# A change to a kernel

A Trainium2 kernel in raw Bass. Each change is traced through the code before it is run; then its result is given, and at the end why.

## The inputs

From the reference program:

~~~python
D_MODEL = 2048
BATCH = 1
SEQ = 256
DEPTH = 2
CHUNK = 64
Q_BLOCK = 128
HEAD_DIM = 128
EPS = 1e-6
NEG = -1e30
A_HEADS = D_MODEL // (2 * HEAD_DIM)
A_LEFT_CHUNKS = 8
A_BAND = (A_LEFT_CHUNKS + 1) * CHUNK
A_REL_CLIP = 128
B_HEADS = D_MODEL // (4 * HEAD_DIM)
B_V_DIM = 2 * HEAD_DIM
C_HEADS = D_MODEL // HEAD_DIM
C_LATENT = D_MODEL // 8
IDX_HEADS = 8
IDX_DIM = 64
IDX_TOPK = 256
T5_BUCKETS = 32
T5_MAX_DIST = 128
T5_HEADS = B_HEADS + C_HEADS
D_FF = ((8 * D_MODEL + 3 * 256 - 1) // (3 * 256)) * 256
A_W = A_HEADS * HEAD_DIM
B_QK_W = B_HEADS * 2 * HEAD_DIM
B_V_W = B_HEADS * B_V_DIM
EVEN_PROJ = 3 * A_W + 2 * B_QK_W + B_V_W
EVEN_MIX = A_W + B_V_W
C_Q_W = C_HEADS * HEAD_DIM
ODD_PROJ = C_Q_W + C_LATENT + IDX_HEADS * IDX_DIM + IDX_DIM + IDX_HEADS
N_EVEN = (DEPTH + 1) // 2
N_ODD = DEPTH // 2
DEPTH_2 = 1
D_MIX = D_MODEL
C_CONV = D_MIX // 2
HEAD_DIM_2 = 64
N_HEADS = (D_MIX - C_CONV) // HEAD_DIM_2
N_KV = 2
GROUP = N_HEADS // N_KV
CONV_WIDTH = 31
def setup_inputs(seed=0):
    out = dict(first_inputs(seed))
    for name, value in second_inputs(seed + 1).items():
        if name != "x":
            out[name + "_2"] = value
    return out
def setup_inputs(seed=0):
    import zlib
    import numpy as np
    out = dict(_drawn_inputs(seed))
    spreads = {}
    factors = {'ffn_norm': 3.153,
     'final_norm': 5.817,
     'b_subln': 3.859,
     'c_kv_norm': 8.0,
     'b_in_2': 8.0,
     'conv_b_2': 25.689,
     'conv_ln_g_2': 3.733,
     'conv_ln_b_2': 29.855,
     'sinks_2': 26.337,
     'b_out_2': 27.392,
     'ln_b_2': 2.885}
    for name, (base, spread) in spreads.items():
        noise = np.random.default_rng([zlib.crc32(name.encode()), seed]).standard_normal(out[name].shape)
        drawn = base * np.exp(spread * noise) if base else spread * noise
        out[name] = __import__('jax').numpy.asarray(drawn.astype(out[name].dtype))
    for name, factor in factors.items():
        out[name] = (out[name] * factor).astype(out[name].dtype)
    return out
~~~

## The kernel

This version passes the check below. Parts that the changes do not touch are left out, as marked.

~~~python
import numpy as np
import concourse.bass as bass
from concourse import mybir
F32, F32R = mybir.dt.float32, mybir.dt.float32r
ACT, ALU = mybir.ActivationFunctionType, mybir.AluOpType
P = 128
D, S, FF = 2048, 256, 5632
KT, FT = D // P, FF // P
NEG = -1e30
LOWEST = -3e38
EPS, LN_EPS = 1e-6, 1e-5
HD = 128
# ... lines 13 to 25 left out
class Seg:
# ... lines 27 to 34 left out
    def first(self, k):
# ... lines 36 to 38 left out
    def group(self, i, k):
        return self.gb + k + self.G * i
    def end(self, i, k):
        return self.ub + self.first(k + 1) + self.U * i
def build(nc, a):
# ... lines 44 to 54 left out
    hs = sb("hs", [P, KT, 2, S], F32R)
# ... lines 56 to 103 left out
    turnb = at("turnb", [P, 4, S], F32, off[0] - 6144)
# ... lines 105 to 124 left out
    PS = nc.alloc_psum_tensor("PS", [P, 2, 512], F32)
# ... lines 126 to 128 left out
    per_use = {"n": {"sq": 8, "D": 6, "A": 2, "hi": 16, "lo": 16, "T": 4},
# ... lines 130 to 155 left out
    s_hi, s_lo = sem("hi"), sem("lo")
    s_mm = sem("mm")
    s_cross, s_drain = sem("cross"), sem("drain")
    def hi(e, u, j):
# ... lines 160 to 163 left out
    def lo(e, u, j):
# ... lines 165 to 167 left out
    def load(e, seg, i, j, src, wide=0):
# ... lines 169 to 178 left out
    def mul_T(e, bank, j, k0, rhs, first, last, tiles=(0, 1)):
        w = ws[j % RING]
        for kk in range(UK):
            for c in tiles:
                wh, wl = (w[:, kk, h, c * P:(c + 1) * P] for h in (0, 1))
                both = rhs[:, k0 + kk].rearrange("p h s -> p (h s)")
                st, end = first and kk == 0, last and kk == UK - 1
# ... lines 186 to 191 left out
    def mul_N(e, bank, j, k0, lhs, first, last):
        w = ws[j % RING]
        for kk in range(UK):
            for b in (0, 1):
                xh, xl = (lhs[:, k0 + kk, h, b * P:(b + 1) * P] for h in (0, 1))
                for n, (x_, h) in enumerate(((xh, 0), (xh, 1), (xl, 0))):
                    ins = e.matmul(PG[:, bank + b, 0:UC], x_, w[:, kk, h, :], start=first and kk == 0 and n == 0,
                                   stop=last and kk == UK - 1 and n == 2)
        return ins
    def mul_W(e, j, k0, lhs, first, last, out, ready=lambda kk: None):
        w = ws[j % RING].rearrange("p (k m) h c -> p k m h c", m=2)
        for kk in (0, 1):
            ready(kk)
            for b in (0, 1):
                xh, xl = (lhs[:, k0 + kk, h, b * P:(b + 1) * P] for h in (0, 1))
                for n, (x_, h) in enumerate(((xh, 0), (xh, 1), (xl, 0))):
                    ins = e.matmul(out[:, b, :], x_, w[:, kk, :, h, :], start=first and kk == 0 and n == 0, stop=last and kk == 1 and n == 2)
        return ins
    def group_pe(e, seg, i, k, mul, hooks={}, h_wait=None, free=None, in_halves=False):
        n = seg.groups[k]
        if free:
            free()
        else:
            e.wait_ge(s_drain, seg.group(i, k) + 1)
        for j in range(n):
            jj = seg.first(k) + j
            if not (in_halves and j == 0):
                e.wait_ge(s_lo, seg.unit(i, jj) + RING + 1)
            if h_wait:
                h_wait(j)
            mul(e, seg.banks[k], jj, j, j == 0, j == n - 1).then_inc(s_mm, 1)
            if j in hooks:
                hooks[j]()
    def group_side(e, seg, i, k, split, drain, hooks={}, more=True):
        n = seg.groups[k]
        for j in range(n):
            jj = seg.first(k) + j
            if ("early", j) in hooks:
                hooks["early", j]()
            late = ("late", j) in hooks
            if j == n - 1 and not late:
                drain(i)
            if more:
                split(e, seg.unit(i, jj) + AHEAD, jj)
            if late:
                hooks["late", j]()
                drain(i)
            if j in hooks:
                hooks[j]()
    def T_mul(rhs):
        return lambda e, bank, jj, j, first, last: mul_T(e, bank, jj, UK * j, rhs, first, last)
    def N_mul(lhs):
        return lambda e, bank, jj, j, first, last: mul_N(e, bank, jj, UK * j, lhs, first, last)
    def W_mul(lhs):
        return lambda e, bank, jj, j, first, last: mul_W(e, jj, 2 * j, lhs, first, last, PG[:, bank:bank + 2])
# ... lines 247 to 256 left out
    gD1 = Seg(1, [22] * 4, [0, 2, 0, 2])
# ... lines 258 to 265 left out
    in_two = [sg.ub + 8 * g + j for sg, p in ((gA, "A"), (gBs, "B")) for g, kind in enumerate(order_of[p]) if kind == "X" for j in range(8)]
# ... lines 267 to 290 left out
    def stream(seg, source, unroll=False, begun=0, wide=0):
        def sp(e):
            def body(i, first=False, last=False):
                for k, n in enumerate(seg.groups):
                    for j in range(n):
                        if not (first and seg.first(k) + j < begun):
                            load(e, seg, i, seg.first(k) + j, source(i, k, j), wide)
# ... lines 298 to 305 left out
    def crossing(e, seg, i, k, m=2):
# ... lines 307 to 309 left out
    def scaled_drain(e, seg, i, k, dst, crossed, n, scale=1.0):
# ... lines 311 to 317 left out
    def x_load(e, c, part=slice(0, QT), name=""):
        at_ = slice(c * QT + part.start, c * QT + part.stop)
# ... lines 320 to 358 left out
    def setup_dve(e):
        rise(e, "dve")
        e.sem_inc(s_drain, 2)
# ... lines 362 to 371 left out
        lo(e, 1, 1)
        slice_lo(e, 0, (2, 3))
        lo(e, 2, 2)
        slice_lo(e, 1)
        lo(e, 3, 3)
        lines_first(e)
    def slice_lo(e, c, tiles=range(4)):
        hs_lo(e, "n0", 0, c, lambda t: stage(2 * c + t // 2)[:, t % 2, :], tiles)
    def slice_hi(e, c, tiles=range(4)):
        hs_hi(e, "n0", 0, c, lambda t: stage(2 * c + t // 2)[:, t % 2, :], tiles)
    def lines_first(e):
# ... lines 383 to 388 left out
        for b, n0 in enumerate(T5_STARTS):
            n1 = T5_STARTS[b + 1] if b < 15 else 256
            e.tensor_copy(lineB[:, P + n0:P + n1], tab[:, b:b + 1].to_broadcast([20, n1 - n0])).then_inc(sem("lines"), 1)
    def lines_second(e):
        w(e, "tabD", 3)
        for b, n0 in enumerate(T5_STARTS):
# ... lines 395 to 422 left out
    def setup_act(e):
        rise(e, "act")
        def table(part, n, at_row, src, name):
            e.dma_start(rows[at_row:at_row + n, part, :], src.rearrange("(t p) -> t p", p=P)).then_inc(sem(name), 16)
# ... lines 427 to 444 left out
        hi(e, 1, 1)
        slice_hi(e, 0, (2, 3))
        hi(e, 2, 2)
        squares(e, "n0", 0)
        slice_hi(e, 1)
        hi(e, 3, 3)
# ... lines 451 to 454 left out
    turned = PS[:].rearrange("p m (t s) -> p (m t) s", t=2)
    junk = cross[:, 0].rearrange("p a s -> p (a s)")
    def squares(e, p, g):
        for b in (0, 1):
            w(e, p + "sq", 2 * g + b)
            e.activation(junk, xr[:, b, 512 * g:512 * (g + 1)], ACT.Square, accum_out=ss[:, b, g:g + 1]).then_inc(sem(p + "sq"), 1)
    def hs_hi(e, p, gain, g, src, tiles=range(4)):
        for t in tiles:
            n = 4 * g + t
            w(e, p + "T", 2 * g + t // 2 + 1 if p == "n0" else g + 1)
            e.activation(hs[:, n, 0, :], src(t), ACT.Copy, scale=gains[:, gain, n:n + 1]).then_inc(sem(p + "hi"), 1)
    def hs_lo(e, p, gain, g, src, tiles=range(4)):
        for t in tiles:
            n = 4 * g + t
            w(e, p + "hi", 4 * g + 2 * (t // 2) + 2)
            e.scalar_tensor_tensor(hs[:, n, 1, :], src(t), gains[:, gain, n:n + 1], hs[:, n, 0, :].bitcast(F32), ALU.mult, ALU.subtract).then_inc(sem(p + "lo"), 1)
    def rows_turn(e, p, g, seg):
        e.wait_ge(s_drain, seg.group(0, g) + 3)
        w(e, p + "lo", 4 * g)
        for t in range(4):
            for b in (0, 1):
                n = 4 * g + t
                ins = e.transpose(turned[:, t, b * P:(b + 1) * P], xr[:, b, n * P:(n + 1) * P], ident[:])
        ins.then_inc(sem(p + "T"), 1)
    def turn_block(e, src, n):
        r, c = 32 * (n // 4), 32 * (n % 4)
        blocks_in = src[r:r + 32].rearrange("p b (t c) -> p b t c", c=P)[:, :, :, c:c + 32]
        blocks_out = turnb[c:c + 32].rearrange("p t (b s) -> p b t s", s=P)[:, :, :, r:r + 32]
        return e.transpose(blocks_out, blocks_in)
    def rows_blocks(e, p, g, part):
        if part[0] == 0:
            w(e, p + "lo", 4 * g)
        for n in part:
# ... lines 488 to 499 stand in the diff
        for r in (2 * c + n for n in part):
            w(e, "xload0a" if r == 0 else f"xload{c}", 32)
            for t in (0, 1):
                for b in (0, 1):
                    ins = e.transpose(stage(r)[:, t, b * P:(b + 1) * P], xr[:, b, (2 * r + t) * P:(2 * r + t + 1) * P], ident[:])
            ins.then_inc(sem("n0T"), 1)
    def keep_busy(e, n):
        for _ in range(n):
            e.transpose(PO[:, 1, 384:512], ident[:], ident[:])
    def setup_pe(e):
        rise(e, "pe")
        e.sem_inc(s_mm, RING)
        w(e, "id", 3)
        keep_busy(e, 10)
        w(e, "rowsA", 16)
        e.transpose(PO[:, 0, 0:KT], rows[0:KT, 0, :], ident[0:KT, 0:KT]).then_inc(sem("tabT"), 1)
        keep_busy(e, 7)
        x_pe(e, 0, (0,))
        keep_busy(e, 8)
    def tables_pe(e):
        w(e, "rowsB", 176)
        e.transpose(PO[:, 0, KT:5 * KT], rows[0:4 * KT, 1, :], ident[0:4 * KT, 0:4 * KT])
        e.transpose(PO[:, 0, 128:202], rows[0:74, 2, :], ident[0:74, 0:74]).then_inc(sem("tabT"), 1)
        w(e, "rowsC", 64)
        for t in range(4):
            ins = e.transpose(PO[:, 1, t * P:(t + 1) * P], nat[:, t, :], ident[:])
        ins.then_inc(sem("tabT"), 1)
    def rstd_a(e, p, src, n, eps, i=0):
        e.tensor_scalar(na[:], src, 1.0 / n, eps, ALU.mult, ALU.add).then_inc(sem(p + "D"), 1)
    def rstd_act(e, p, i=0):
        w(e, p + "D", 5 * i + 1)
# ... lines 531 to 533 left out
    def rstd_b(e, p, i=0):
# ... lines 535 to 539 left out
        for c, f in enumerate(steps):
# ... lines 541 to 547 left out
    def norm_first(e, p):
        w(e, p + "sq", 8)
        e.reduce_sum(tot, ss, axis=mybir.AxisListType.X).then_inc(sem(p + "D"), 1)
        w(e, p + "D", 1)
        e.tensor_scalar(na[:, 0:2], tot, 1.0 / D, EPS, ALU.mult, ALU.add).then_inc(sem(p + "D"), 1)
    def norm_act(e, p):
        w(e, p + "D", 2)
        e.activation(nt[:, 0:2], na[:, 0:2], ACT.Ln).then_inc(sem(p + "A"), 1)
        w(e, p + "A", 1)
        e.activation(ny[:, 0:2], nt[:, 0:2], ACT.Exp, scale=-0.5).then_inc(sem(p + "A"), 1)
    def norm_second(e, p):
        a_, y_, t_ = na[:, 0:2], ny[:, 0:2], nt[:, 0:2]
        w(e, p + "A", 2)
        e.tensor_tensor(t_, a_, y_, ALU.mult).then_inc(sem(p + "D"), 1)
        w(e, p + "D", 3)
        e.tensor_tensor(t_, t_, y_, ALU.mult).then_inc(sem(p + "D"), 1)
        w(e, p + "D", 4)
        e.tensor_scalar(t_, t_, -0.5, 1.5, ALU.mult, ALU.add).then_inc(sem(p + "D"), 1)
        w(e, p + "D", 5)
        e.tensor_tensor(rnT, y_, t_, ALU.mult).then_inc(sem(p + "D"), 1)
        w(e, p + "D", 6)
# ... lines 569 to 580 left out
    def residual(seg, W, lhs, p, gain, unit_wait, pe_hooks={}, act_hooks={}, dve_hooks={}, free=None):
        each = 4 if seg.groups[0] == 8 else 2
        def pe(e):
            for g in range(4):
                group_pe(e, seg, 0, g, W_mul(lhs), {} if g else hooked(e, pe_hooks), unit_wait(e), (lambda: free(e)) if free and g == 0 else None)
        def act(e):
            for g in range(4):
                group_side(e, seg, 0, g, hi, lambda _: None, {16 // each: lambda: rows_hi(e, p, g - 1, gain)} if g else hooked(e, act_hooks))
                e.wait_ge(s_drain, seg.group(0, g) + 3)
                squares(e, p, g)
        def dve(e):
            for g in range(4):
                def drain(_):
                    e.wait_ge(s_mm, seg.end(0, g) + RING)
                    xx = xr[:, :, 512 * g:512 * (g + 1)]
                    q = seg.banks[g]
                    e.tensor_tensor(xx, xx, PG[:, q:q + 2, :], ALU.add).then_inc(s_drain, 1)
                hk = {j: (lambda j=j: rows_blocks(e, p, g - 1, range(each * j, each * (j + 1)))) for j in range(16 // each)}
                hk[16 // each + 1] = lambda: rows_lo(e, p, g - 1, gain)
                group_side(e, seg, 0, g, lo, drain, hk if g else hooked(e, dve_hooks))
        phase(sp=stream(seg, lambda i, k, j: wide_cols(W, j, k * 2 * UC), wide=1), pe=pe, act=act, dve=dve)
    def ffn(p, seg, segd, l, before_seg, norm, own, pn, gain):
        sil = cross[:].rearrange("p a b s -> p a (b s)")
        nat_f = qst[:].rearrange("p a b s -> p a (b s)")
        gates, ups = (PG[:, q:q + 2] for q in seg.banks)
        last = seg.n - 1
        cross_before = {"f0": 0, "f1": 31}[p]
        def gate_free(e, i):
            e.wait_ge(s_cross, cross_before + i + 1)
        def turn(e, i, j):
            if j == 0:
                w(e, p + "u", i + 1)
                w(e, p + "f", i)
            for n in (2 * j, 2 * j + 1):
                ins = turn_block(e, nat_f, n)
            if j == 7:
                ins.then_inc(sem(p + "T"), 1)
        def turn_hi(e, i):
            w(e, p + "T", i + 1)
            e.activation(fs[:, bass.ds(4 * i, 4), 0, :], turnb[:], ACT.Copy).then_inc(sem(p + "fh"), 1)
        def turn_lo(e, i):
            w(e, p + "fh", i + 1)
            e.tensor_tensor(fs[:, bass.ds(4 * i, 4), 1, :], turnb[:], fs[:, bass.ds(4 * i, 4), 0, :].bitcast(F32), ALU.subtract).then_inc(sem(p + "f"), 1)
# ... lines 624 to 631 stand in the diff
        def act(e):
            def body(i, first, last):
                def silu(i):
                    if first:
                        w(e, norm + "D", 6)
                    w(e, p + "u", i)
                    e.wait_ge(s_mm, seg.end(i, 0) + RING)
# ... lines 639 to 645 stand in the diff
            def body(i, first, last):
                def up(i):
                    w(e, p + "T", i)
                    e.wait_ge(s_mm, seg.end(i, 1) + RING)
                    gate_free(e, i)
                    for b in (0, 1):
                        ins = e.scalar_tensor_tensor(nat_f[:, b], ups[:, b, :], rnT[:, b:b + 1], sil[:, b], ALU.mult, ALU.mult)
                        if b == 0:
                            ins.then_inc(s_drain, 1)
# ... lines 655 to 661 stand in the diff
        residual(segd, a["w_down"][l], fs, pn, gain, lambda e: (lambda j: w(e, p + "f", j // 2 + 1)),
                 {}, {8: lambda e: turn_hi(e, last), 9: lambda e: e.preload_act_table_set(LOG_EXP)},
                 {**{j: (lambda e, j=j: turn(e, last, j)) for j in range(8)}, 9: lambda e: turn_lo(e, last)},
                 free=lambda e: gate_free(e, last))
    def scores(e, p, j, q, k, deps=lambda: None):
        deps()
        w(e, p + "pT", j)
        for h in (0, 1):
            e.matmul(PS[:, h, 0:S], q(h, 1), k(h), start=True, stop=True)
            ins = e.matmul(PS[:, h, S:384], q(h, 0), k(h)[:, 0:P], start=True, stop=True)
        ins.then_inc(sem(p + "S"), 1)
    def maxima(e, p, j, m1, m0, init=lambda h: LOWEST, tables=lambda: None):
        tables()
        w(e, p + "S", j + 1)
        w(e, p + "T", j)
        w(e, p + "mw", j)
        n = 130 + "ABCD".index(p)
        e.memset(small[:, n:n + 1], 0.0).then_inc(sem(p + "mw"), 1)
        for h in (0, 1):
            for c, (src, m) in enumerate(((slice(0, S), m1(h)), (slice(S, 384), m0(h)))):
                e.tensor_tensor_reduce(out=ts[:, h, src], in0=PS[:, h, src], in1=m, scale=1.0, scalar=init(h), op0=ALU.add,
                                       op1=ALU.max, accum_out=mx[:, 2 * h + c:2 * h + c + 1]).then_inc(sem(p + "mx"), 1)
        w(e, p + "mx", 4 * j + 4)
        e.tensor_scalar(nmx, mx, -1.0, None, ALU.mult).then_inc(sem(p + "nm"), 1)
    def exps(e, p, j):
        w(e, p + "nm", j + 1)
        for h in (0, 1):
            for c, src in enumerate((slice(0, S), slice(S, 384))):
                n = 2 * h + c
                e.activation(ts[:, h, src], ts[:, h, src], ACT.Exp, bias=nmx[:, n:n + 1], accum_out=sm[:, n:n + 1]).then_inc(sem(p + "e"), 1)
    def norms(e, p, j):
        w(e, p + "e", 4 * j + 4)
        e.reciprocal(rs, sm).then_inc(sem(p + "r"), 1)
        w(e, p + "r", j + 1)
        for h in (0, 1):
            for c, src in enumerate((slice(0, S), slice(S, 384))):
# ... lines 698 to 724 left out
    def even(seg, p, c0):
# ... lines 726 to 732 left out
        def turn_pair(e, pp, j, part):
            x = number(pp, j)
            if part[0] == 0:
                g = [n for n, kind in enumerate(order_of[pp]) if kind == "X"][j]
                e.wait_ge(s_drain, (gA if pp == "A" else gBs).group(0, g) + 3)
            for n in part:
# ... lines 739 to 742 left out
            if part[-1] == 15:
# ... lines 744 to 753 left out
        def soft(e, pp, j):
# ... lines 755 to 760 left out
            for c, src in enumerate((slice(0, S), slice(S, 384))):
# ... lines 762 to 764 left out
            for c, src in enumerate((slice(0, S), slice(S, 384))):
# ... lines 766 to 768 left out
        def V_(e, pp, j):
            sg = gA if pp == "A" else gBs
            e.wait_ge(s_drain, sg.group(0, at_v[pp][j // 2]) + 3)
# ... lines 772 to 808 left out
        def start_hooks(name, e):
            return {k: hooked(e, v) for k, v in {
                "pe": {0: {0: lambda e: x_pe(e, 1), 1: lambda e: (x_pe(e, 2), tables_pe(e)), 3: lambda e: x_pe(e, 3)}, 1: {1: lam_pe}},
                "act": {0: {0: lambda e: squares(e, "n0", 1), 1: lambda e: slice_hi(e, 2), 2: lambda e: squares(e, "n0", 2), 3: lambda e: slice_hi(e, 3),
                            4: lambda e: squares(e, "n0", 3), 5: lambda e: norm_act(e, "n0")}, 1: {2: lam_act}},
                "dve": {0: {1: lambda e: slice_lo(e, 2), 2: lines_second, 3: lambda e: slice_lo(e, 3), 4: lambda e: norm_first(e, "n0"), 5: lambda e: (norm_second(e, "n0"), root_scale(e))},
                        1: {3: lam_dve}}}[name].items()}
        def put(at, g, u, d, f, early=False):
            g, u = g + (u + d) // 8, (u + d) % 8
            u = ("early", u) if early else u
            at[g, u] = (lambda f0=at[g, u]: (f0(), f())) if (g, u) in at else f
        def pair_steps(name, e, at, pp, j, g):
# ... lines 821 to 832 left out
            else:
                for n in range(4):
                    at_g, at_u = (g, n - 1) if n else (g - 1, 7)
                    if at_g >= 0:
                        put(at, at_g, at_u, 0, lambda n=n: turn_pair(e, pp, j, range(4 * n, 4 * n + 4)), early=True)
                put(at, g, 4, 1, lambda: max_(e, pp, j), early=True)
# ... lines 839 to 841 left out
        def norm_steps(name, e, at, j, g, u, later):
# ... lines 843 to 849 left out
            else:
                put(at, g, u, 3, lambda: b_a(e, j), early=True)
                put(at, g, u, 4 + later, lambda: b_on(e, j))
                put(at, g, u, 5 + later, lambda: b_lo(e, j))
        def steps(name, e):
            at = {}
            if not is_b:
                for g, v in start_hooks(name, e).items():
                    at.update({(g, j): f for j, f in v.items()})
                for j, g in enumerate((1, 3, 4)):
                    pair_steps(name, e, at, "A", j, g)
                if name == "dve":
                    put(at, 5, 7, 0, lambda: turn_pair(e, "A", 3, range(4)), early=True)
# ... lines 863 to 866 left out
            for j, g in enumerate((1, 2, 4, 5)):
                pair_steps(name, e, at, "B", j, g)
            return at
        def run(name):
            def f(e):
                at = steps(name, e)
                for g, kind in enumerate(order_of[p]):
                    first = g == 0
                    hk = {j: f_ for (g_, j), f_ in at.items() if g_ == g}
                    if name == "pe":
                        if first and not is_b:
                            def ready(j, kk):
                                if j == 0:
                                    if kk:
                                        x_pe(e, 0, (1,))
                                    e.wait_ge(s_lo if kk else sem("half_lo"), RING + 1 if kk else 1)
                                w(e, "n0lo", 2 * j + kk + 1)
                            def by_tile(e, bank, jj, j, f_, l_):
                                return mul_W(e, jj, 2 * j, hs, f_, l_, PG[:, bank:bank + 2], lambda kk: ready(j, kk))
                            group_pe(e, seg, 0, 0, by_tile, hk, in_halves=True)
                        else:
                            group_pe(e, seg, 0, g, W_mul(hs), hk)
                    elif name == "act":
                        def drain(_):
                            e.wait_ge(s_mm, seg.end(0, g) + RING)
                            pairs_seen = number(p, order_of[p][:g].count("X"))
                            if kind == "X":
                                e.wait_ge(sem("rq"), 1)
                                w(e, "qkT", pairs_seen - 1)
                            for b in (0, 1):
                                out = natqk[:, pairs_seen % 2, b, :] if kind == "X" else vab[:, order_of[p][:g].count("V"), b, :]
                                ins = e.activation(out, PG[:, seg.banks[g] + b, :], ACT.Copy, scale=(column if kind == "X" else rnT)[:, b:b + 1])
                            ins.then_inc(s_drain, 1)
                        group_side(e, seg, 0, g, hi, drain, hk)
                    else:
                        group_side(e, seg, 0, g, lo, lambda _: None, hk)
# ... lines 903 to 919 left out
        def weights(e):
            for g, kind in enumerate(order_of[p]):
# ... lines 922 to 928 left out
        return {"S": S_, "max": max_, "T": T_, "soft": soft, "pt": pt_, "V": V_, "sq": b_sq, "st": b_st, "a": b_a, "on": b_on, "hi": b_hi, "lo": b_lo}
    even(gA, "A", 0)
    f = even(gBs, "B", 3072)
    residual(gEO, a["even_w_out"][0], os_, "n1", 2, lambda e: (lambda j: w(e, "Bos", 2 * j - 6) if j > 3 else w(e, "Aos", j + 1)),
             {0: lambda e: (f["T"](e, "B", 3), f["V"](e, "B", 2)), 1: lambda e: (f["st"](e, 2), f["V"](e, "B", 3)), 2: lambda e: f["st"](e, 3)},
             {0: lambda e: (f["sq"](e, 2), f["pt"](e, "B", 3)), 1: lambda e: (f["sq"](e, 3), rstd_act(e, "B", 2)), 2: lambda e: (f["hi"](e, 2), rstd_act(e, "B", 3)),
              4: lambda e: f["hi"](e, 3)},
             {("early", 1): lambda e: f["a"](e, 2), 1: lambda e: f["on"](e, 2), ("early", 2): lambda e: f["a"](e, 3), 2: lambda e: f["lo"](e, 2),
              3: lambda e: (f["on"](e, 3), f["lo"](e, 3))})
    ffn("f0", gF0, gD0, 0, gEO, "n1", 2, "n2", 1)
# ... lines 939 to 954 left out
    def score(e, h):
        w(e, "kic", 2)
        e.wait_ge(s_drain, gI.group(0, 2 + h // 4) + 3)
# ... lines 958 to 962 left out
        ins.then_inc(sem("is"), 1)
# ... lines 964 to 968 left out
    def add(e, h):
# ... lines 970 to 973 left out
        for c, src in enumerate((slice(0, S), slice(S, 384))):
            wc = wi[:, 8 * (1 - c) + h:8 * (1 - c) + h + 1]
            e.scalar_tensor_tensor(sc[:, src], ts[:, h % 2, src], wc, sc[:, src], ALU.mult, ALU.add).then_inc(sem("isum"), 1)
    def top(e, r):
        if r == 0:
            w(e, "isum", 16)
        for c, src in enumerate((slice(0, S), slice(S, 384))):
            w(e, "tk", 4 * r)
            e.max(out=top8[:, 8 * c:8 * c + 8], in_=sc[:, src]).then_inc(sem("tk"), 1)
        for c, src in enumerate((slice(0, S), slice(S, 384))):
# ... lines 984 to 991 left out
    def idx_pe(e):
        def sel():
            e.wait_ge(s_drain, gI.group(0, 0) + 3)
# ... lines 995 to 999 left out
        group_pe(e, gI, 0, 0, lambda e, buf, jj, j, f, l: mul_T(e, buf, jj, UK * j, hs, f, l, tiles=(0,)),
                 {0: lambda: rows_turn(e, "n2", 3, gD0)}, h_wait=lambda j: w(e, "n2lo", 4 * j + 4))
        group_pe(e, gI, 0, 1, T_mul(hs), {0: lambda: spread_pe(e, "n2"), 1: sel})
        group_pe(e, gI, 0, 2, T_mul(hs), {1: lambda: cst_pe(e)})
        group_pe(e, gI, 0, 3, T_mul(hs), {1: lambda: score(e, 0), 3: lambda: score(e, 2)})
    def idx_act(e):
# ... lines 1006 to 1009 left out
        def square_c():
            e.wait_ge(s_drain, gI.group(0, 1) + 3)
# ... lines 1012 to 1016 left out
        for k in range(4):
            hk = ({("early", 0): lambda: rows_hi(e, "n2", 3, 1), 0: lambda: norm_act(e, "n2")}, {2: kic}, {0: square_c, 2: lambda: rstd_act(e, "c"), 3: c_hi}, {1: lambda: (relu(e, 0), relu(e, 1)), 3: lambda: (relu(e, 2), relu(e, 3))})[k]
# ... lines 1019 to 1022 left out
            group_side(e, gI, 0, k, hi, over, hk)
    def idx_dve(e):
# ... lines 1025 to 1044 left out
        for k in range(4):
            hk = ({("early", 0): lambda: (norm_first(e, "n2"), rows_lo(e, "n2", 3, 1)), 0: lambda: (norm_second(e, "n2"), spread_diag(e, "n2"))}, {0: clear}, {1: c_mean, 2: c_norm},
                  {0: c_lo, 1: lambda: (add(e, 0), add(e, 1)), 2: lambda: block_c(e), 3: lambda: (add(e, 2), add(e, 3))})[k]
            def drain(_):
                if k == 0:
                    spread_copy(e, "n2")
                scaled_drain(e, gI, 0, k, dst[k], 11, k).then_inc(s_drain, 1)
            group_side(e, gI, 0, k, lo, drain, hk)
# ... lines 1053 to 1066 left out
    def u_pe(e):
        def keys(e, bank, jj, j, first, last):
            wk = ws[jj]
            for h in range(4):
                for t in (0, 1):
                    wh, wl = (wk[:, h, m, t * P:(t + 1) * P] for m in (0, 1))
                    xh, xl = (cs[:, t, m, :] for m in (0, 1))
                    for n, (w_, x_) in enumerate(((wh, xh), (wh, xl), (wl, xh))):
                        ins = e.matmul(PG[:, bank + h // 2, (h % 2) * S:(h % 2 + 1) * S], w_, x_, start=t == 0 and n == 0, stop=t == 1 and n == 2)
            return ins
        def values(e, buf, jj, j, first, last):
            wv = ws[jj]
            for b in (0, 1):
                for t in (0, 1):
                    c = slice(t * P, (t + 1) * P)
                    for n, (x_, w_) in enumerate(((0, 0), (0, 1), (1, 0))):
                        ins = e.matmul(PO[:, b, :], cs[:, t, x_, b * P:(b + 1) * P], wv[:, :, w_, c], start=t == 0 and n == 0, stop=t == 1 and n == 2)
            return ins
        def body(i, *_):
            for k in range(4):
                group_pe(e, gU, i, k, values if k % 2 else keys, {0: lambda: score(e, 4 + k)} if i == 0 and k % 2 == 0 else {}, h_wait=lambda j: w(e, "cs", 2))
# ... lines 1088 to 1091 left out
    def u_act(e):
        def body(i, *_):
            for k in range(4):
# ... lines 1095 to 1100 left out
                group_side(e, gU, i, k, hi, drain, {0: lambda: (relu(e, 4 + k), relu(e, 5 + k))} if i == 0 and k % 2 == 0 else {})
        body(0)
        body(1)
    def u_dve(e):
        def body(i, *_):
            for k in range(4):
                def drain(i):
# ... lines 1108 to 1114 left out
                    e.sem_inc(s_drain, 1)
                group_side(e, gU, i, k, lo, drain, {0: lambda: top(e, k)} if i else {0: lambda: (add(e, 4 + k), add(e, 5 + k))} if k % 2 == 0 else {})
# ... lines 1117 to 1120 left out
    def c_S(e, j, par):
        scores(e, "C", j, lambda h, b: qst[:, par, h, b * P:(b + 1) * P], lambda h: kC[:, bass.ds(2 * j + h, 1), :][:, 0, :],
               lambda: e.wait_ge(s_drain, gQ.gb + j + 3))
# ... lines 1124 to 1129 left out
    def c_pool(e):
        w(e, "sel", 2)
        def prepare(j, par):
            w(e, "Cmx", 4 * j)
            for c, (m, s_) in enumerate(((slice(0, S), slice(0, S)), (slice(0, P), slice(S, 384)))):
# ... lines 1135 to 1139 left out
            e.wait_ge(s_drain, gU.group(1, 3) + 3)
            e.tensor_copy(vs[par][:], vC[:, :, bass.ds(UC * j, UC)]).then_inc(sem("Cvs"), 1)
        e.wait_ge(s_drain, gU.group(1, 3) + 3)
# ... lines 1143 to 1146 left out
    def c_hooks(name, e, j, par):
# ... lines 1148 to 1156 left out
        return {("early", 1) if prev is None else 1: lambda: c_max(e, j), ("early", 3): lambda: norms(e, "C", j),
                3: lambda: prev is None or out_lo(e, "C", prev, 2 * prev)}
    def c_run(name):
        def f(e):
            def body(i, first, last):
                for k in (0, 1):
                    j = 2 * i + k - 1
                    hk = c_hooks(name, e, None if first and k == 0 else j, 1 - k)
                    if first and k == 0 and name == "dve":
                        hk = {n: (lambda n=n: (top(e, 4 + n), selection(e) if n == 3 else None)) for n in range(4)}
                    if name == "pe":
                        group_pe(e, gQ, i, k, T_mul(hs), hk)
                    elif name == "act":
                        group_side(e, gQ, i, k, hi, lambda i: crossing(e, gQ, i, k), hk)
                    else:
                        group_side(e, gQ, i, k, lo, lambda i: scaled_drain(e, gQ, i, k, qst[:, k], 19, 4 + 2 * i + k, SCALE).then_inc(s_drain, 1), hk)
            loop(e, 4, body, peel_first=True)
            if name == "pe":
                flips(e, "C", 6)
            elif name == "act":
                flipped(e, "C", 6)
        return f
    phase(sp=stream(gQ, lambda i, k, j: cols(Wo, j, 512 * i + UC * k)), pe=c_run("pe"), act=c_run("act"), dve=c_run("dve"), pool=c_pool)
    residual(gOO, a["odd_w_out"][0], os_, "n3", 3, lambda e: (lambda j: w(e, "Cos", j + 1)),
             {0: lambda e: (c_S(e, 7, 1), c_V(e, 6, 0)), 3: lambda e: flips(e, "C", 7), 4: lambda e: c_V(e, 7, 1)},
             {0: lambda e: out_hi(e, "C", 6, 12), ("early", 1): lambda e: exps(e, "C", 7), 3: lambda e: flipped(e, "C", 7), 4: lambda e: out_hi(e, "C", 7, 14)},
             {0: lambda e: c_max(e, 7), 1: lambda e: out_lo(e, "C", 6, 12), ("early", 2): lambda e: norms(e, "C", 7), ("early", 5): lambda e: out_lo(e, "C", 7, 14)})
    ffn("f1", gF1, gD1, 1, gOO, "n3", 3, "n4", 4)
    W2 = a["w_in_2"][0]
    nat_c = qst[:].rearrange("p a b s -> p a (b s)")
    def convw_dve(e):
        w(e, "bv", 80)
        for c in range(0, P, 32):
            ins = e.transpose(convw[c:c + 32], cwn[:].rearrange("p (t c) -> p t c", c=P)[:, :, c:c + 32])
        ins.then_inc(sem("cw"), 1)
    def prepare2_pool(e):
        e.wait_ge(s_mm, gD1.end(0, 3) + RING)
# ... lines 1194 to 1210 left out
    def rows_out(e, seg, g, m):
        w(e, "gT", 2 * m)
        e.wait_ge(s_mm, seg.end(0, g) + RING)
        e.wait_ge(s_drain, seg.group(0, g) + 2)
# ... lines 1215 to 1217 left out
        ins.then_inc(s_drain, 1)
    def turn_half(e, seg, g, m, h, dst, seen):
        e.wait_ge(s_drain, seg.group(0, g) + 3)
# ... lines 1221 to 1263 left out
        w(e, "cw", 1)
        w(e, "hc", n // 2 + 1)
        w(e, "cv", TAP * (n - 1))
        e.activation(cacc[:, n, :], hc[:, n, 0:S], ACT.Identity, scale=convw[:, n, 0:1], bias=cb[:, n:n + 1]).then_inc(sem("ci"), 1)
        e.activation(cacc2[:, n % 2, :], hc[:, n, 1:1 + S], ACT.Copy, scale=convw[:, n, 1:2]).then_inc(sem("ci"), 1)
    def start_at(e, name, g, j):
        if (name, g, j) in begins:
            tap_start(e, begins[name, g, j])
    def cv_turn(e, i):
        w(e, "n4lo", 16)
        for h in (0, 1):
            turn_half(e, gCv, i, i, h, PSB[h], 2 * i)
    def cv_out(e, i):
        w(e, "p2", 3)
        half_out(e, i, 0, PSB[0], hc[:, 2 * i:2 * i + 2, CONV_W - 1:], bin2[:, 2 * i:2 * i + 2])
        w(e, "hc", i)
        half_out(e, i, 1, PSB[1], kst, bin2[:, 8 + 2 * i:10 + 2 * i], ACT.Sigmoid)
    def cv_mul(e, i):
        w(e, "gE", 2 * i + 2)
        hv = hc[:, 2 * i:2 * i + 2, CONV_W - 1:]
        e.tensor_tensor(hv, hv, kst[:], ALU.mult).then_inc(sem("hc"), 1)
    def row_scale(e):
        w(e, "bv", 80)
        e.activation(rows2[:, 0, :], rows2[:, 0, :], ACT.Copy, scale=ALPHA).then_inc(sem("ga"), 1)
    def x_norm(e, n):
        b, q = n // 4, slice(512 * (n % 4), 512 * (n % 4 + 1))
        w(e, "ga", 1)
        w(e, "n4T", 4)
        e.scalar_tensor_tensor(xr[:, b, q], xr[:, b, q], rnT[:, b:b + 1], rows2[:, 0, q], ALU.mult, ALU.mult).then_inc(sem("xg"), 1)
    def x_bias(e, n):
        b, q = n // 4, slice(512 * (n % 4), 512 * (n % 4 + 1))
        w(e, "xg", n + 1)
# ... lines 1296 to 1306 stand in the diff
            if i == 1:
                hk[4] = lambda: (tap_start(e, 0), tap_start(e, 1))
            def drain(_):
                if i == 0:
                    w(e, "n4D", 6)
                rows_out(e, gCv, i, i)
            group_side(e, gCv, 0, i, hi, drain, hk)
    def cv_dve(e):
        for i in range(4):
            hk = {j: (lambda j=j: taps_at(e, "Cv", i, j)) for j in range(8)}
# ... lines 1317 to 1324 stand in the diff
            group_side(e, gCv, 0, i, lo, lambda _: None, hk)
    phase(sp=stream(gCv, lambda i, k, j: [W2.rearrange("(t p) n -> p t n", p=P)[:, 2 * j:2 * j + 2, 1024 * m + UC * k:1024 * m + UC * (k + 1)] for m in (0, 1)], wide=2), pe=cv_pe, act=cv_act, dve=cv_dve)
    def kv_pe(e):
        group_pe(e, gK2, 0, 0, N_mul(hs), {1: lambda: cv_turn(e, 3)})
    def kv_act(e):
        def drain(_):
            e.wait_ge(s_mm, gK2.end(0, 0) + RING)
            w(e, "hc", 4)
            for b in (0, 1):
                ins = e.activation(kst[:, b, 0:P], PG[:, gK2.banks[0] + b, 0:P], ACT.Copy, scale=rnT[:, b:b + 1])
            ins.then_inc(sem("kr"), 1)
            e.activation(bq[:], bin2[:, 24:32], ACT.Copy, scale=SCALE2).then_inc(sem("bq"), 1)
        hk = {j: (lambda j=j: start_at(e, "K2", 0, j)) for j in range(4)}
        hk[2] = lambda: (cv_out(e, 3), start_at(e, "K2", 0, 2))
        group_side(e, gK2, 0, 0, hi, drain, hk)
    def kv_dve(e):
        def drain(_):
            w(e, "kr", 1)
            e.wait_ge(s_drain, gK2.gb + 2)
            for b in (0, 1):
                ins = e.scalar_tensor_tensor(vst[:, b, 0:P], PG[:, gK2.banks[0] + b, P:UC], rnT[:, b:b + 1], bvrow[:], ALU.mult, ALU.add)
            ins.then_inc(s_drain, 1)
        hk = {j: (lambda j=j: taps_at(e, "K2", 0, j)) for j in range(4)}
        hk[2] = lambda: (cv_mul(e, 3), taps_at(e, "K2", 0, 2))
        group_side(e, gK2, 0, 0, lo, drain, hk)
    phase(sp=stream(gK2, lambda i, k, j: cols(W2, j, 4096)), pe=kv_pe, act=kv_act, dve=kv_dve)
    def k_turn(e):
        w(e, "kr", 1)
        for b in (0, 1):
            ins = e.transpose(PO[:, 0, b * P:(b + 1) * P], kst[:, b, 0:P], ident[:])
        ins.then_inc(sem("kT"), 1)
    def k_out(e):
# ... lines 1357 to 1369 left out
    def q2_pe(e):
        for g in (0, 1):
# ... lines 1372 to 1374 left out
            group_pe(e, gQ2, 0, g, W_mul(hs), hk)
    def q2_act(e):
        for g in (0, 1):
# ... lines 1378 to 1382 left out
            group_side(e, gQ2, 0, g, hi, lambda _: rows_out(e, gQ2, g, 4 + g), hk)
    def q2_dve(e):
        for g in (0, 1):
# ... lines 1386 to 1388 left out
            group_side(e, gQ2, 0, g, lo, lambda _: None, hk)
# ... lines 1390 to 1417 left out
    def d_norm(e, n):
        w(e, "Dr", n + 1)
        for h in (0, 1):
            for c, src in enumerate((slice(0, S), slice(S, 384))):
# ... lines 1422 to 1437 left out
    def d_V(e, n):
# ... lines 1439 to 1441 left out
        e.wait_ge(s_drain, gK2.group(0, 0) + 3)
# ... lines 1443 to 1455 left out
        seg, g = ((gQ2, 1), (gAG, 0), (gAG, 1), (gCG, 0), (gCG, 1))[m - 5]
# ... lines 1457 to 1477 left out
    def gate_run(seg, name_of, n0, m0):
        def pe(e):
            for g in (0, 1):
# ... lines 1481 to 1488 left out
                group_pe(e, seg, 0, g, W_mul(hs), hk)
        def act(e):
            for g in (0, 1):
                hk = {}
                for half in (0, 1):
                    n, j = n0 + 2 * g + half, 4 * half
                    hk["early", j] = lambda n=n: n == 0 or flipped(e, "D", n - 1)
# ... lines 1496 to 1504 left out
                group_side(e, seg, 0, g, hi, lambda _: rows_out(e, seg, g, m0 + g), hk)
        def dve(e):
            for g in (0, 1):
                hk = {}
                for half in (0, 1):
                    n, j = n0 + 2 * g + half, 4 * half
                    hk[j] = lambda j=j: taps_at(e, name_of, g, j)
                    hk["early", j + 1] = lambda n=n: d_max(e, n)
                    hk[j + 1] = lambda j=j: taps_at(e, name_of, g, j + 1)
                    hk["early", j + 2] = lambda n=n: d_sum(e, n)
# ... lines 1515 to 1522 left out
                group_side(e, seg, 0, g, lo, lambda _: None, hk)
# ... lines 1524 to 1606 left out
    so_act.update({14: lambda e: row_squares(e, 0), 17: lambda e: row_squares(e, 1), 25: lambda e: row_squares(e, 2)})
    def tail_pool(e):
        e.wait_ge(s_mm, gCG.end(0, 1) + RING)
        for n_, name in enumerate(("ln_g_2", "ln_b_2")):
# ... lines 1611 to 1617 left out
    def row_squares(e, g):
        w(e, "rec", 1)
        for b in (0, 1):
            w(e, "part", 2 * g + b + 1)
# ... lines 1622 to 1628 left out
    so_dve.update({18: lambda e: row_gain(e, 0), 20: lambda e: row_gain(e, 1), 27: lambda e: row_gain(e, 2)})
# ... lines 1630 to 1634 left out
    def so_run(name):
        def f(e):
            def add_dve(k, end):
                e.wait_ge(s_mm, end + RING)
                g, q = 2 * i + k, gSO.banks[k]
                if g == 0:
                    e.wait_ge(s_drain, gSO.gb + 2)
                for b in (0, 1):
                    v = xr[:, b, g * 2 * UC:(g + 1) * 2 * UC]
                    e.tensor_tensor_reduce(out=v, in0=v, in1=PG[:, q + b, :], scale=1.0, scalar=0.0, op0=ALU.add, op1=ALU.add,
                                           accum_out=parts[:, b, g:g + 1]).then_inc(sem("part"), 1)
                w(e, "part", 2 * g + 2)
                e.sem_inc(s_drain, 1)
                if g == 0:
                    e.tensor_scalar(away, parts[:, :, 0], -1.0 / 512, None, ALU.mult).then_inc(sem("rec"), 1)
            for i in range(2):
                for jj in range(16):
                    u = gSO.unit(i, jj)
                    k, n = so_first(i, jj)
                    rows = order[n]
                    ends = last_of.get(jj) if i == 0 else k if n == 7 else None
                    if name == "pe":
                        if n == 0:
                            e.wait_ge(s_drain, gSO.group(i, k) + 1)
                        e.wait_ge(s_lo, u + RING + 1)
                        w(e, "y", (3, 4, 5, 6, 1, 1, 2, 2)[rows])
                        mul_W(e, jj, 2 * rows, os_, n == 0, n == 7, PG[:, gSO.banks[k]:gSO.banks[k] + 2]).then_inc(s_mm, 1)
                        if u - gSO.ub in so_pe:
                            so_pe[u - gSO.ub](e)
                        continue
                    if ends is not None:
                        if name == "dve":
                            add_dve(ends, u + 1)
                    if name == "dve" and u - gSO.ub in so_early:
                        so_early[u - gSO.ub](e)
                    if u + AHEAD < TOTAL:
                        (hi if name == "act" else lo)(e, u + AHEAD, jj)
                    at_unit = (so_act if name == "act" else so_dve).get(u - gSO.ub)
                    if at_unit:
                        at_unit(e)
# ... lines 1675 to 1697 left out
    def ln_dve(e):
        w(e, "part", 8)
# ... lines 1700 to 1724 left out
        for c, f in enumerate(steps):
# ... lines 1726 to 1780 left out
~~~

## The check

Each version is built for the chip and then run in the instruction-level simulator with its race detector on. The run must end, and the outputs must be finite and agree with the reference within bounds. A version can fail by a data race, a semaphore race, a deadlock, NaN or inf, wrong values, a read of memory that it has not written, or a refusal by the build. The simulator fills memory that was never written with NaN and refuses most reads of bytes that still belong to an earlier tile.

## Change 1, to the kernel above

~~~diff
--- before.py
+++ after.py
@@ -488,12 +488,17 @@
             ins = turn_block(e, xr[:, :, 512 * g:512 * (g + 1)], n)
         if part[-1] == 15:
             ins.then_inc(sem(p + "T"), 1)
-    def rows_src(g):
-        return (lambda t: turnb[:, t, :]) if g < 3 else (lambda t: turned[:, t, :])
+    def rows_src(p, g):
+        return (lambda t: turned[:, t, :]) if p == "n2" and g == 3 else (lambda t: turnb[:, t, :])
     def rows_hi(e, p, g, gain):
-        hs_hi(e, p, gain, g, rows_src(g))
+        hs_hi(e, p, gain, g, rows_src(p, g))
     def rows_lo(e, p, g, gain):
-        hs_lo(e, p, gain, g, rows_src(g))
+        hs_lo(e, p, gain, g, rows_src(p, g))
+    def last_rows(e, p, seg, part):
+        def f(c):
+            e.wait_ge(s_drain, seg.group(0, 3) + 3)
+            rows_blocks(e, p, 3, c)
+        return {("early", j): (lambda c=c: f(c)) for j, c in enumerate(part)}
     def x_pe(e, c, part=(0, 1)):
         if c > 1:
             w(e, "n0lo", 4 * (c - 1))
@@ -624,8 +629,7 @@
         def pe(e):
             def body(i, first, last):
                 for k in (0, 1):
-                    hk = {1: lambda: rows_turn(e, norm, 3, before_seg)} if first and k == 0 else {}
-                    group_pe(e, seg, i, k, W_mul(hs), hk,
+                    group_pe(e, seg, i, k, W_mul(hs), {},
                              (lambda j: w(e, norm + "lo", 2 * j + 2)) if first and k == 0 else None,
                              None if first or k else lambda: gate_free(e, i - 1))
             loop(e, seg.n, body, peel_first=True)
@@ -639,7 +643,7 @@
                     for b in (0, 1):
                         ins = e.activation(sil[:, b], gates[:, b, :], ACT.Silu, scale=rnT[:, b:b + 1])
                     ins.then_inc(s_cross, 1)
-                group_side(e, seg, i, 0, hi, silu, {0: lambda: norm_act(e, norm), 1: lambda: rows_hi(e, norm, 3, own)} if first else {})
+                group_side(e, seg, i, 0, hi, silu, {1: lambda: norm_act(e, norm), 3: lambda: rows_hi(e, norm, 3, own)} if first else {})
                 group_side(e, seg, i, 1, hi, lambda i: None, {} if first else {0: lambda: turn_hi(e, i - 1)})
             loop(e, seg.n, body, peel_first=True)
         def dve(e):
@@ -655,7 +659,7 @@
                     ins.then_inc(sem(p + "u"), 1)
                     w(e, p + "u", i + 1)
                     e.sem_inc(s_drain, 1)
-                group_side(e, seg, i, 0, lo, lambda i: None, {0: lambda: norm_first(e, norm), 1: lambda: norm_second(e, norm), 2: lambda: rows_lo(e, norm, 3, own)} if first else {j: (lambda j=j: turn(e, i - 1, j)) for j in range(8)})
+                group_side(e, seg, i, 0, lo, lambda i: None, {**last_rows(e, norm, before_seg, (range(5), range(5, 10), range(10, 16))), 0: lambda: norm_first(e, norm), 2: lambda: norm_second(e, norm), 3: lambda: rows_lo(e, norm, 3, own)} if first else {j: (lambda j=j: turn(e, i - 1, j)) for j in range(8)})
                 group_side(e, seg, i, 1, lo, up, {} if first else {1: lambda: turn_lo(e, i - 1)})
             loop(e, seg.n, body, peel_first=True)
         phase(sp=stream(seg, lambda i, k, j: wide_cols(a["w_up" if k else "w_gate"][l], j, 2 * i * UC), wide=1), pe=pe, act=act, dve=dve)
@@ -1296,11 +1300,11 @@
         e.tensor_tensor(xr[:, b, q], xr[:, b, q], rows2[:, 1, q], ALU.add).then_inc(sem("xg"), 1)
     def cv_pe(e):
         for i in range(4):
-            hk = {1: lambda: cv_turn(e, i - 1)} if i else {1: lambda: rows_turn(e, "n4", 3, gD1)}
+            hk = {1: lambda: cv_turn(e, i - 1)} if i else {}
             group_pe(e, gCv, 0, i, W_mul(hs), hk, h_wait=None if i else lambda j: w(e, "n4lo", 2 * j + 2))
     def cv_act(e):
         for i in range(4):
-            hk = {0: lambda: norm_act(e, "n4"), 1: lambda: rows_hi(e, "n4", 3, 4), 3: lambda: row_scale(e)}
+            hk = {1: lambda: norm_act(e, "n4"), 3: lambda: rows_hi(e, "n4", 3, 4), 4: lambda: row_scale(e)}
             if i:
                 hk = {j: (lambda j=j: start_at(e, "Cv", i, j)) for j in range(8)}
                 hk[2] = lambda: (cv_out(e, i - 1), start_at(e, "Cv", i, 2))
@@ -1317,8 +1321,9 @@
             if i:
                 hk[3] = lambda: (cv_mul(e, i - 1), taps_at(e, "Cv", i, 3))
             if i == 0:
-                hk = {0: lambda: norm_first(e, "n4"), 1: lambda: norm_second(e, "n4"), 2: lambda: rows_lo(e, "n4", 3, 4), 3: lambda: convw_dve(e)}
-                hk.update({j: (lambda j=j: (x_norm(e, 2 * j - 8), x_norm(e, 2 * j - 7))) for j in range(4, 8)})
+                hk = {0: lambda: norm_first(e, "n4"), 2: lambda: norm_second(e, "n4"), 3: lambda: rows_lo(e, "n4", 3, 4), 4: lambda: convw_dve(e)}
+                hk.update(last_rows(e, "n4", gD1, (range(5), range(5, 10), range(10, 16))))
+                hk.update({j: (lambda j=j: [x_norm(e, n) for n in range(3 * j - 15, min(3 * j - 12, 8))]) for j in range(5, 8)})
             if i == 1:
                 hk.update({j: (lambda j=j: (x_bias(e, 2 * j), x_bias(e, 2 * j + 1))) for j in range(3)})
                 hk[3] = lambda: (cv_mul(e, 0), x_bias(e, 6), x_bias(e, 7))
~~~

### Trace

1. Hunks in order.
- `rows_src(p, g)`: `turned` (PSUM, PS) only for n2 group 3, otherwise `turnb` (SBUF, 4·256·4 = 4096 bytes per partition).
- New `last_rows`: DVE hooks at ("early", 0), ("early", 1), ("early", 2), each waiting on `s_drain` and calling `rows_blocks(e, p, 3, c)`, which touches `xr`, `turnb`, `p+"lo"` and `p+"T"`.
- ffn PE: `rows_turn(e, norm, 3, before_seg)` goes.
- ffn ACT: `norm_act` 0→1, `rows_hi` 1→3.
- ffn DVE: `norm_second` 1→2, `rows_lo` 2→3, `last_rows` added.
- cv PE, ACT, DVE: the same for n4 with gD1; `row_scale` 3→4, `convw_dve` 3→4, `x_norm` spread over hooks 5 to 7.

2. Do the T counts still meet the waits? `residual` calls `rows_blocks` for g-1 = 0, 1, 2, one increment each at `part[-1] == 15`. The new parts are 0..4, 5..9 and 10..15, which cover 16 blocks; the last ends at 15 and makes the fourth increment. `hs_hi` for g = 3 waits `g + 1` = 4, and `x_norm` waits `n4T` 4. The removed PE transpose made exactly the fourth, so the total stays 4 and has one producer.

3. Is `xr` group 3 complete before the transposes read it? The residual drain is DVE `tensor_tensor(...).then_inc(s_drain, 1)`. Two initial counts plus groups 0..3 of the segment give `seg.group(0, 3) + 3`, which `f(c)` awaits. The Trainium skill's VectorE page says a same-engine read after write needs a semaphore, and this wait supplies it. For f0 the segment is gEO, for f1 gOO, for n4 gD1: each is the residual just before.

4. Can group 3 overwrite `turnb` while group 2 is being read? Part 0 has `part[0] == 0`, so `w(e, p + "lo", 12)` runs. `hs_lo` for tiles 8..11 makes lo 12, and each lo waited for the hi of its pair (10, then 12), so the ACT reads ended too. Parts 1 and 2 follow on the same queue. That WAR is closed.

5. Who next writes `turnb`? In ffn, `turn(e, 0, 0)` waits `p+"u"` 1. That increment comes from `up(0)`, after `s_mm` reaches `seg.end(0, 1) + RING`. PE reached it only after `h_wait(7)` = lo 16, and lo 16 follows hi 16. The `p+"f"` wait of 0 gives nothing, but this chain orders both readers of group 3 before the new write.

6. Can the later hooks deadlock? The first group has 8 units:
- DVE: early 0 part 0, lo split, hook 0 `norm_first` (D 1, 2); early 1, split; early 2 makes T 4, split, hook 2 `norm_second` waits A 2; hook 3 `rows_lo` waits hi 14, 16.
- ACT: split 0, split 1, `norm_act` waits D 2; split 2, split 3, `rows_hi` waits T 4.

D 2 comes before any DVE need of ACT hook 1. T 4 comes at early 2, before DVE waits A 2, and its own waits are only lo 12 and the drain. At hook 3 both engines have split only unit 3+AHEAD. PE runs units 0..5 on lo 12 and stops at j = 6 on lo 14. The split at 3+AHEAD wants the slot of unit 3+AHEAD-RING, which is below 6 with AHEAD no larger than RING. Those constants and the bodies of `hi` and `lo` are left out. The hooks do not form a cycle.

7. The norm chain: `norm_first` waits sq 8, whose last two come from ACT `squares(e, p, 3)` at the end of the residual. `silu` waits `norm+"D"` 6 in unit 7, and D 6 is issued at DVE hook 2. `norm_second` waits A 2. Order D1, D2, A1, A2, D3..D6 is unchanged.

8. Does losing PE's `rows_turn` drop an order that another access used? It waited for the drain and lo 12 before writing PS. The first gate group still waits `s_drain` at `seg.group(i, k) + 1`, which guards its PG pair. PS next takes n2's `rows_turn`, with its own waits, and in cv the halves in `cv_turn`, which waits `n4lo` 16. The `hs` tiles 12..15 are rewritten by ACT after T 4; DVE had awaited `s_mm` of the residual before that, so PE's earlier reads of `hs` have finished. PE no longer touches `xr` here, which removes one reader.

9. n2 group 3 in `idx_pe`: `rows_turn` still writes `turned`, and `rows_src("n2", 3)` picks `turned`. Groups 0..2 of n2 pick `turnb`, matching `rows_blocks`. Both call sites pass `p`, so no stale signature remains among printed lines.

10. Operand rules: `turn_block` with 512·3..2048 has the same form as groups 0..2, 32×32 blocks, SBUF to SBUF. ACT and DVE now read SBUF in place of PSUM. `hs_lo` has `turnb[:, t, :]` and `hs[:, n, 0, :]`, both starting at partition 0, so the page's quadrant hang does not arise.

11. cv, i = 0: `hk` is rebuilt, then early 0, 1, 2 are added, then `range(3 * j - 15, min(3 * j - 12, 8))`: j = 5 gives 0, 1, 2; j = 6 gives 3, 4, 5; j = 7 gives 6, 7. All eight, in order. `xg` reaches 8, and at i = 1 `x_bias(n)` waits n+1. `x_norm` waits `ga` 1, made by ACT hook 4, which waits only `bv` 80. In-place writes to `xr` come after T 4 and after sq 8 was awaited by `norm_first`. `rnT` was finished by D 6, awaited at the end of `norm_second`. `convw_dve` at 4 precedes the taps of the later groups.

12. Is `turnb` free during cv i = 0? It sits at `off[0] - 6144`, so it overlays an earlier allocation. Formerly its last n4 use ended in gD1's last group; now it lives until cv hook 3. `prepare2_pool` starts after `s_mm` reaches `gD1.end(0, 3) + RING`, and its destinations (lines 1194 to 1210) and the map at 56 to 103 are left out. PE's last gD1 wait is on `fs`, live together with `turnb` in ffn, so buffers laid over `fs` miss `turnb`. The printed writes of cv i = 0 are qst in the drain at unit 7, after lo 16, `convw` at hook 4 after `rows_lo`, and `xr`. No printed line puts a load on `turnb`, but none excludes it.

13. In ffn during i = 0 the other writer is `sil` in `cross`; in later trips `silu` runs while `turnb` is live, with no `turnb` wait, so they are used as disjoint.

14. Weighing: counts, orders and hook progress close. The riskiest new access is DVE's write of `turnb` for n4 group 3 beside the Pool loads; its known readers are closed by `w(e, p + "lo", 4 * g)`, while overlap with a left-out buffer stays the residual risk, a data race if real. The forecast is a pass.

Verdict before the run: it passes the check (chance of passing: 77 in 100).

### Result

The version passed the check.

## Why change 1 passed

A near version failed with a data race:

~~~text
RaceCondition: Single-core race (core 0)
READ(x_49) without proper synchronization with prior op WRITE(x_49) which is DVE instruction #553, but this READ is only synchronized with DVE instructions through #551.
Prior Instruction I-5395 : DVE TensorTensor wait:S[mm]>=132 out=[dt.float32@x_49_set+1536:[[4096, 128], [2048, 2], [1, 512]]] in=[dt.float32@x_49_set+1536:[[4096, 128], [2048, 2], [1, 512]], dt.float32@PG_set+1024:[[2048, 128], [1, 1024]]] op=AluOpType.add  update:S[drain]++1
Current Instruction I-5399 : DVE StreamTranspose wait:S[n_lo]>=28 out=[dt.float32@turnb_96_set:[[1024, 32], [128, 2], [256, 4], [1, 32]]] in=[dt.float32@x_49_set+1536:[[4096, 32], [2048, 2], [128, 4], [1, 32]]] 
~~~

From that version to this one:

~~~diff
--- before.py
+++ after.py
@@ -495,6 +495,9 @@
     def rows_lo(e, p, g, gain):
         hs_lo(e, p, gain, g, rows_src(p, g))
-    def last_rows(e, p, part):
-        return {("early", j): (lambda c=c: rows_blocks(e, p, 3, c)) for j, c in enumerate(part)}
+    def last_rows(e, p, seg, part):
+        def f(c):
+            e.wait_ge(s_drain, seg.group(0, 3) + 3)
+            rows_blocks(e, p, 3, c)
+        return {("early", j): (lambda c=c: f(c)) for j, c in enumerate(part)}
     def x_pe(e, c, part=(0, 1)):
         if c > 1:
@@ -657,5 +660,5 @@
                     w(e, p + "u", i + 1)
                     e.sem_inc(s_drain, 1)
-                group_side(e, seg, i, 0, lo, lambda i: None, {**last_rows(e, norm, (range(5), range(5, 10), range(10, 16))), 0: lambda: norm_first(e, norm), 2: lambda: norm_second(e, norm), 3: lambda: rows_lo(e, norm, 3, own)} if first else {j: (lambda j=j: turn(e, i - 1, j)) for j in range(8)})
+                group_side(e, seg, i, 0, lo, lambda i: None, {**last_rows(e, norm, before_seg, (range(5), range(5, 10), range(10, 16))), 0: lambda: norm_first(e, norm), 2: lambda: norm_second(e, norm), 3: lambda: rows_lo(e, norm, 3, own)} if first else {j: (lambda j=j: turn(e, i - 1, j)) for j in range(8)})
                 group_side(e, seg, i, 1, lo, up, {} if first else {1: lambda: turn_lo(e, i - 1)})
             loop(e, seg.n, body, peel_first=True)
@@ -1320,5 +1323,5 @@
             if i == 0:
                 hk = {0: lambda: norm_first(e, "n4"), 2: lambda: norm_second(e, "n4"), 3: lambda: rows_lo(e, "n4", 3, 4), 4: lambda: convw_dve(e)}
-                hk.update(last_rows(e, "n4", (range(5), range(5, 10), range(10, 16))))
+                hk.update(last_rows(e, "n4", gD1, (range(5), range(5, 10), range(10, 16))))
                 hk.update({j: (lambda j=j: [x_norm(e, n) for n in range(3 * j - 15, min(3 * j - 12, 8))]) for j in range(5, 8)})
             if i == 1:
~~~

The easiest place to break was the first early hook after the residual. DVE adds group 3 into `xr` with `e.tensor_tensor(xx, xx, PG[:, q:q + 2, :], ALU.add).then_inc(s_drain, 1)`. Soon after, in the next phase, DVE transposes the same columns.

The line that keeps it right is `e.wait_ge(s_drain, seg.group(0, 3) + 3)` in `last_rows`. It needs the initial 2 plus the increments through group 3, so it waits for that add.

The near version lacked it. Its message pairs a DVE TensorTensor write of `x_49` at +1536 (512·3, group 3) with a StreamTranspose that waits only on `S[n_lo]>=28`. The read was synchronized through #551, while the write is #553. The 28 is likely 16 of n0 plus 12 of n1, so the pair is likely in f0 after gEO.

`lo` 12 covers the readers of `turnb` for group 2 and says nothing about the add. In the kernel before the change, `rows_turn` on PE carried the same `s_drain` wait.

The deciding rule is that DVE queue order does not make a same-engine read after write safe. The message enforces it, and the Trainium skill's VectorE page measured it on trn2. The n4 site has the same shape; no run shows it failing alone.

The trace in hindsight. Step 3 decided it: it named the DVE add, the DVE transpose and the `s_drain` wait between them. Steps 2, 4, 5, 6, 7 and 11 recount correctly from the printed lines.

Two false steps. Step 13 calls `sil` "the other writer" in ffn during i = 0, but `up` also writes `nat_f` there, and `rows_hi` and `rows_lo` write `hs`. Step 12: "The printed writes of cv i = 0 are qst in the drain at unit 7 [...] `convw` at hook 4 [...] and `xr`". The printed lines also write `hs` tiles 12..15 (`rows_hi`, `rows_lo`), `rows2` (`row_scale`) and the norm's `na`, `nt`, `ny` and `rnT`; the `qst` write itself is left out.

Step 12 rests on the left-out memory map and Pool destinations, step 6 on the left-out `hi`, `lo` and constants, and step 13 on a guess from use. The pass settles these doubts for the simulator only.

To carry over. When a transpose moves from PE to DVE and DVE also wrote its source, check that the removed block's wait on that write moves too: the Trainium skill's VectorE page says the queue does not order such a read after write.
